# A change to a kernel

A Trainium2 kernel in Tile. Each change is traced through the code before it is run; then its result is given, and at the end why.

## The inputs

From the reference program:

~~~python
D_MODEL = 1024
BATCH = 1
SEQ = 128
DEPTH = 4
DEC_BATCH = 1
DEC_SEQ = 512
PAST_LEN = 128
GRID_W = 64
N_MIXERS = 3
LAYER_KIND = tuple(l % N_MIXERS for l in range(DEPTH))
LAYER_SLOT = tuple(LAYER_KIND[:l].count(LAYER_KIND[l]) for l in range(DEPTH))
N_DIFF = LAYER_KIND.count(0)
N_RET = LAYER_KIND.count(1)
N_HGRN = LAYER_KIND.count(2)
DA_HEADS = 8
DA_HEAD_DIM = 64
DA_V_DIM = 2 * DA_HEAD_DIM
DA_WIDTH = DA_HEADS * DA_V_DIM
DA_QK = 2 * DA_HEADS * DA_HEAD_DIM
DA_IN = 2 * DA_QK + 2 * DA_WIDTH
ROPE_BASE = 10000.0
Q_BLOCK = 128
RET_HEADS = 8
RET_DK = 128
RET_DV = 256
RET_WIDTH = RET_HEADS * RET_DV
RET_QK = RET_HEADS * RET_DK
RET_IN = 2 * RET_QK + 2 * RET_WIDTH
HG_HEADS = 8
HG_DK = 128
HG_DV = D_MODEL // HG_HEADS
HG_F = HG_HEADS * HG_DK
HG_WIDTH = HG_HEADS * HG_DV
HG_IN = 3 * HG_F + 2 * HG_WIDTH
CHUNK = 64
EPS = 1e-6
kernel_name = 'hybrid_diff_ret_hgrn2_prefix_denoise_step'
_drawn_inputs = setup_inputs
def setup_inputs(seed: int = 0) -> dict:
    key = jax.random.key(seed)
    ks = jax.random.split(key, 24)
    f32 = jnp.float32
    D = D_MODEL
    def nrm(k, shape, s):
        return jax.random.normal(k, shape, f32) * s
    ret_base = jnp.asarray(np.log(2.0 ** (-5.0 - np.arange(RET_HEADS))), dtype=f32)
    return {
        'x_prompt': nrm(ks[0], (BATCH, SEQ, D), 1.0),
        'x_sample': nrm(ks[1], (DEC_BATCH, DEC_SEQ, D), 1.0),
        'cache_k': nrm(ks[2], (DEC_BATCH, N_DIFF, PAST_LEN, 2 * DA_HEADS, DA_HEAD_DIM), 1.0),
        'cache_v': nrm(ks[3], (DEC_BATCH, N_DIFF, PAST_LEN, DA_HEADS, DA_V_DIM), 1.0),
        'state_ret': nrm(ks[4], (DEC_BATCH, N_RET, 2, RET_HEADS, RET_DK, RET_DV), 0.5),
        'state_hgrn': nrm(ks[5], (DEC_BATCH, N_HGRN, 2, HG_HEADS, HG_DK, HG_DV), 0.5),
        'c': nrm(ks[6], (DEC_BATCH, D), 1.0),
        'c_ctx': nrm(ks[7], (D,), 1.0),
        'w_mod': nrm(ks[8], (DEPTH, D, 3 * D), 0.5 * D ** -0.5),
        'b_mod': nrm(ks[9], (DEPTH, 3 * D), 0.02),
        'g_pre': 1.0 + nrm(ks[10], (DEPTH, D), 0.05),
        'g_post': 1.0 + nrm(ks[11], (DEPTH, D), 0.05),
        'da_w_in': nrm(ks[12], (N_DIFF, D, DA_IN), D ** -0.5),
        'da_w_out': nrm(ks[13], (N_DIFF, DA_WIDTH, D), DA_WIDTH ** -0.5),
        'da_lambda': nrm(ks[14], (N_DIFF, 4, DA_HEAD_DIM), 0.1),
        'da_subln': 1.0 + nrm(ks[15], (N_DIFF, DA_V_DIM), 0.05),
        'ret_w_in': nrm(ks[16], (N_RET, D, RET_IN), D ** -0.5),
        'ret_w_out': nrm(ks[17], (N_RET, RET_WIDTH, D), RET_WIDTH ** -0.5),
        'ret_decay': ret_base + nrm(ks[18], (N_RET, 2, RET_HEADS), 0.05),
        'hg_w_in': nrm(ks[19], (N_HGRN, D, HG_IN), D ** -0.5),
        'hg_w_out': nrm(ks[20], (N_HGRN, HG_WIDTH, D), HG_WIDTH ** -0.5),
        'hg_lb': nrm(ks[21], (2, DEPTH, HG_F), 0.1),
        'hg_norm': 1.0 + nrm(ks[22], (N_HGRN, HG_DV), 0.05),
    }
def setup_inputs(seed=0):
    import zlib
    import numpy as np
    out = dict(_drawn_inputs(seed))
    spreads = {}
    factors = {'state_hgrn': 8.0, 'da_subln': 2.859, 'hg_norm': 4.673}
    for name, (base, spread) in spreads.items():
        noise = np.random.default_rng([zlib.crc32(name.encode()), seed]).standard_normal(out[name].shape)
        drawn = base * np.exp(spread * noise) if base else spread * noise
        out[name] = jnp.asarray(drawn.astype(out[name].dtype))
    for name, factor in factors.items():
        out[name] = (out[name] * factor).astype(out[name].dtype)
    return out
~~~

## The kernel

This version passes the check below. Parts that the changes do not touch are left out, as marked.

~~~python
import math
import types
from contextlib import ExitStack
import numpy as np
import concourse.bass as bass
import concourse.tile as tile
from concourse import mybir
from concourse._compat import with_exitstack
F32 = mybir.dt.float32
F32R = mybir.dt.float32r
U8 = mybir.dt.uint8
U32 = mybir.dt.uint32
# ... lines 13 to 17 left out
P = 128
D = 1024
KT = 8
NS = 512
NP = 128
NT = 5
HEADS = 8
KINDS = (0, 1, 2, 0)
SLOTS = (0, 0, 0, 1)
EPS = 1e-6
# ... lines 28 to 36 stand in the diff
    cols, where = [], {}
    def put(name, a):
        a = np.asarray(a, np.float32).reshape(P, -1)
        where[name] = (sum(c.shape[1] for c in cols), a.shape[1])
        cols.append(a)
    put("ident", np.eye(P))
    t = np.arange(NS)
# ... lines 44 to 55 left out
    tt = np.arange(128)
# ... lines 57 to 65 left out
class Net:
    def __init__(self, ctx, tc, t):
# ... lines 68 to 70 left out
        self.wp = pool("wp", bufs=2)
        self.mp = pool("mp", bufs=1)
        self.dp = pool("dp", bufs=1, space=DRAM)
        self.pp = pool("pp", bufs=1, space=PSUM)
        self.mods, self.modr, self.modp = {}, [], None
        self.mod_owed, self.mod_row = 0, 0
# ... lines 77 to 82 left out
        return self.pp.tile(shape or [P, 2, 512], F32, tag="two", bufs=2, name="two")
    def one(self, shape=None):
        return self.pp.tile(shape or [P, 512], F32, tag="one", bufs=4, name="one")
    def lo(self, out, full, hi, eng=None):
        (eng or self.nc.gpsimd).tensor_tensor(out=out, in0=full, in1=hi.bitcast(F32), op=ALU.subtract)
    def piece(self, src, kn, n, pool=None, eng=None):
        nc = self.nc
        pool = pool or self.wp
        raw = self.wp.tile([P, kn, n], F32, tag="raw", name="raw")
        nc.sync.dma_start(raw, src.rearrange("(k p) n -> p k n", p=P))
        hi = pool.tile([P, kn, n], F32R, tag="whi", bufs=4, name="whi")
        lo = pool.tile([P, kn, n], F32R, tag="wlo", bufs=4, name="wlo")
        nc.scalar.activation(hi, raw, AF.Copy)
        self.lo(lo, raw, hi, eng)
# ... lines 97 to 99 left out
    def unit(self, ps, t0, n, ws, ks=range(KT), first=True, last=True):
        mm = self.nc.tensor.matmul
        for tt in range(t0, t0 + n):
            out = ps[:, tt - t0, :]
            for k in ks:
                wh, wl = ws[k // 4]
                xh, xl = (a[:, k, TOK[tt]:TOK[tt] + 128] for a in (self.hh, self.hl))
                mm(out, xh, wh[:, k % 4, :], start=(first and k == ks[0]), stop=False)
# ... lines 108 to 110 left out
                    yield 1.3
    def proj_a(self, w, c0, use, first=None):
        units = UNITS
        if first is None:
            ws = self.weights(w, c0)
        else:
            ws, done = self.first[first]
            for tr, ps in done:
                use(tr, ps)
            units = ()
            yield from self.mod_next()
        for t0, n in units:
            ps = self.one([P, n, 256])
            yield from self.unit(ps, t0, n, ws)
            if t0 == 2:
                yield from self.mod_next()
            use(slice(t0, t0 + n), ps)
    def proj_b(self, w, c0, use):
        nc = self.nc
        wh, wl = self.piece(w[:, c0:c0 + 128], 8, 128)
        for j in range(2):
            ps = self.one([P, 320])
            c = slice(j * 320, j * 320 + 320)
            for k in range(KT):
                nc.tensor.matmul(ps, wh[:, k, :], self.hh[:, k, c], start=(k == 0), stop=False)
                nc.tensor.matmul(ps, wh[:, k, :], self.hl[:, k, c], start=False, stop=False)
                nc.tensor.matmul(ps, wl[:, k, :], self.hh[:, k, c], start=False, stop=(k == KT - 1))
                if k % 2 == 1:
                    yield 0.8
                if k == 5:
                    yield from self.mod_next()
            use(j, ps)
    def weave(self, main, fill, span, room):
        scale = room / span
        owed = 0.0
        for wait in main:
            owed += wait * scale
            while owed > 0:
                got = next(fill, None)
                if got is None:
                    owed = 0.0
                    break
                owed -= got
        for _ in fill:
            pass
    def setup(self, sp):
        nc, t, cp = self.nc, self.t, self.cp
        rows = sp.tile([96, 4, P], F32, name="rows")
        nc.scalar.dma_start(rows[0:8, 0, :], t["c"].rearrange("b (r p) -> (b r) p", p=P))
        self.ident = self.const(cp, "ident")
        nc.scalar.dma_start(rows[8:16, 0, :], t["c_ctx"].rearrange("(r p) -> r p", p=P))
        nc.scalar.dma_start(rows[:, 1, :], t["b_mod"].rearrange("l (r p) -> (l r) p", p=P))
        nc.scalar.dma_start(rows[0:32, 2, :], t["g_pre"].rearrange("l (r p) -> (l r) p", p=P))
        nc.scalar.dma_start(rows[32:64, 2, :], t["g_post"].rearrange("l (r p) -> (l r) p", p=P))
        nc.scalar.dma_start(rows[0:64, 3, :], t["hg_lb"].rearrange("d l (r p) -> (d l r) p", p=P))
# ... lines 166 to 169 left out
        self.smod = cp.tile([P, KT, 32], F32, name="smod")
        nc.vector.memset(self.smod, 0.0)
        par = cp.tile([P, 240], F32, name="par")
        pt = self.one()
        nc.tensor.transpose(pt[:, 0:16], rows[:16, 0, :], self.ident[:16, :16])
# ... lines 175 to 177 left out
        nc.vector.scalar_tensor_tensor(out=th, in0=th, scalar=1.0, in1=par[:, 0:16], op0=ALU.add, op1=ALU.mult)
        nc.vector.tensor_scalar(out=self.smod[:, :, 0:2], in0=th.rearrange("p (j k) -> p k j", j=2),
                                scalar1=0.5, scalar2=None, op0=ALU.mult)
        pt = self.one()
        for i, n, o in ((1, 96, 0), (2, 64, 96), (3, 64, 160)):
            nc.tensor.transpose(pt[:, o:o + n], rows[:n, i, :], self.ident[:n, :n])
        nc.vector.tensor_copy(par[:, 16:240], pt[:, 0:224])
        self.bmodT = par[:, 16:112].rearrange("p (l r) -> p l r", l=4)
        self.gpre = par[:, 112:144].rearrange("p (l r) -> p l r", l=4)
        self.gpost = par[:, 144:176].rearrange("p (l r) -> p l r", l=4)
        self.lbl = par[:, 176:240].rearrange("p (d l r) -> p d l r", d=2, l=4)
# ... lines 189 to 196 stand in the diff
        if self.modp is None:
            return
        l, b, acc = self.modp
# ... lines 200 to 217 stand in the diff
        while self.mod_owed >= 1 and self.modr:
# ... lines 219 to 250 stand in the diff
    def rstd(self, pool, ss, n, mean, mul=1.0, tag="rs", bufs=1, by=None):
        nc = self.nc
        m = pool.tile([P, n], F32, tag=tag + "m", bufs=bufs, name="ms")
        if by is None:
            nc.vector.tensor_scalar(out=m, in0=ss, scalar1=mul * mul / mean, scalar2=mul * mul * EPS, op0=ALU.mult, op1=ALU.add)
        else:
            nc.vector.tensor_tensor(out=m, in0=by, in1=by, op=ALU.mult)
            nc.vector.tensor_scalar(out=m, in0=m, scalar1=mean * EPS, scalar2=None, op0=ALU.mult)
            nc.vector.tensor_tensor(out=m, in0=m, in1=ss, op=ALU.add)
# ... lines 260 to 263 left out
    def pre(self, pool, xt, xh):
        nc = self.nc
        ss = pool.tile([P, 1], F32, tag="sx", bufs=2, name="sx")
        nc.scalar.activation(xh, xt, AF.Square, accum_out=ss)
        rs = self.rstd(pool, ss, 1, D, bufs=4)
        nc.scalar.activation(xh, xt, AF.Copy, scale=rs)
    def turn(self, pool, l, tt, xh):
        nc = self.nc
        mt = self.mods[l]
# ... lines 273 to 277 left out
        nc.vector.tensor_tensor(out=h, in0=pt, in1=mt[:, 8:16, v:v + 1].to_broadcast([P, KT, P]), op=ALU.mult)
        nc.vector.tensor_tensor(out=h, in0=h, in1=mt[:, 0:8, v:v + 1].to_broadcast([P, KT, P]), op=ALU.add)
        self.put_h(h, tt)
    def enter(self, l):
        kind = KINDS[l]
        w = self.w_in[kind][SLOTS[l]]
        chunks = [self.weights(w, c0) for c0 in FIRST[kind]]
        self.first = [(ws, []) for ws in chunks]
        def step(tt):
            if tt in (0, 2):
                for _, done in self.first:
                    done.append((slice(tt, tt + 2), self.one([P, 2, 256])))
            elif tt == 4:
                ps = self.two()
                for i, (_, done) in enumerate(self.first):
                    done.append((slice(4, 5), ps[:, i:i + 1, 0:256]))
            for ws, done in self.first:
                tr, ps = done[-1]
                for _ in self.unit(ps[:, tt - tr.start:tt - tr.start + 1, :], tt, 1, ws):
                    pass
        return step
    def put_h(self, src, tt, eng=None, k0=0):
        nc = self.nc
        hi, lo = (a[:, k0:k0 + src.shape[1], TOK[tt]:TOK[tt] + 128] for a in (self.hh, self.hl))
        nc.scalar.activation(hi, src, AF.Copy)
        self.lo(lo, src, hi, eng)
    def post(self, pool, yg, ssq, xt):
        nc = self.nc
        ss = pool.tile([P, 1], F32, tag="ss", bufs=2, name="ss")
        nc.vector.tensor_tensor(out=ss, in0=ssq[:, 0:1], in1=ssq[:, 1:2], op=ALU.add)
        rs = self.rstd(pool, ss, 1, D, bufs=4)
        nc.vector.scalar_tensor_tensor(out=xt, in0=yg, scalar=rs, in1=xt, op0=ALU.mult, op1=ALU.add)
    def y_to_h(self, y, tt, n=KT, m=4):
        nc = self.nc
        for k0 in range(0, n, m):
            ks = range(k0, min(n, k0 + m))
            pt = self.one([P, 4, P]) if m == 4 else self.two([P, 8, P])
# ... lines 315 to 318 left out
    def wide(self, w, c0, pool=None, eng=None):
        return [self.piece(w[i * 256:i * 256 + 256, c0:c0 + 512], 2, 512, pool, eng) for i in range(4)]
    def wide_unit(self, ps, tt, ws, ks, first=True, last=True):
        mm = self.nc.tensor.matmul
        for k in ks:
            wh, wl = (a[:, k % 2, :] for a in ws[k // 2])
            xh, xl = (a[:, k, TOK[tt]:TOK[tt] + 128] for a in (self.hh, self.hl))
            mm(ps, xh, wh, start=(first and k == ks[0]), stop=False)
            mm(ps, xh, wl, start=False, stop=False)
            mm(ps, xl, wh, start=False, stop=(last and k == ks[-1]))
            if k % 2 == 1 or k == ks[-1]:
                yield 1.3
    def tail(self, l, y, hold, st=None):
        w = self.w_out[KINDS[l]][SLOTS[l]]
        two = KINDS[l] == 1
        ys = [y[:, tt, :] for tt in range(NT)]
        if two:
            for tt, (tag, bufs, dt) in enumerate((("sg", 2, F32), ("vh", 2, F32R), ("vl", 2, F32R), ("mraw", 2, F32), ("mraw", 2, F32))):
                if tag == "mraw":
                    ys[tt] = self.wp.tile([P, 4, 256], dt, tag=tag, bufs=bufs, name="ys")
                else:
                    ys[tt] = st.mp.tile([P, NT, 256], dt, tag=tag, bufs=bufs, name="ys")[:, 0:4, :]
                ys[tt] = ys[tt].rearrange("p a b -> p (a b)").bitcast(F32)
                self.nc.sync.dma_start(ys[tt], self.y_dram[:, tt, :])
        for tt in range(NT):
            yield from self.y_to_h(ys[tt], tt, KT if two else 6)
        self.held = {}
        self.ow = self.wide(w[0:D, :], 0)
        for tt in range(hold):
            ps = self.held[tt] = self.one()
            yield from self.wide_unit(ps, tt, self.ow, range(KT if two else 6), last=False)
        if not two:
# ... lines 351 to 354 left out
            for tt in range(hold):
                yield from self.wide_unit(self.held[tt], tt, self.ow, (6,), False, False)
# ... lines 357 to 359 left out
        for tt in range(NT):
# ... lines 361 to 363 left out
    def out_layer(self, l, y):
        nc, tc = self.nc, self.tc
        last = l == self.depth - 1
        mt = self.mods[l]
        w = self.w_out[KINDS[l]][SLOTS[l]]
        two = KINDS[l] == 1
        held, ow = self.held, self.ow
        with tc.tile_pool(name=f"op{l}", bufs=1, reuse_waits="tile") as op:
            w1 = self.wide(w[0:D, :], 512, op, nc.vector) if two else None
            xt = []
            for tt in range(NT):
                xt.append(op.tile([P, D], F32, tag="xt", bufs=3, name="xt"))
                nc.sync.dma_start(xt[tt], self.x_in[tt])
            gb = op.tile([P, 2, D], F32, name="gb")
            ssq = op.tile([P, NT, 2], F32, name="ssq")
            yo = op.tile([P, NT, 2 if two else 1, 512], F32, name="yo")
            xh = {}
            def run(ps, tt, ws, ks=range(KT), first=True, last=True):
                for _ in self.wide_unit(ps, tt, ws, ks, first, last):
                    pass
            def gates():
                for v in range(2):
                    pt = self.two([P, KT, P])
                    for k in range(KT):
# ... lines 388 to 395 stand in the diff
                    ps = held.get(tt)
                    if ps is None:
                        ps = self.one() if tt < 4 else self.two()[:, 0, :]
                        run(ps, tt, ow, last=tt >= 3)
                        if tt < 3:
                            held[tt] = ps
                    if tt not in held:
                        nc.scalar.activation(yo[:, tt, 0, :], ps, AF.Copy)
                w0 = self.wide(w[D:2 * D, :], 0)
                for tt in range(NT):
                    ps = self.one()
# ... lines 407 to 410 left out
                    if tt > 0:
                        for _ in self.y_to_h(y[:, tt - 1, :], tt - 1, m=8):
                            pass
                w1 = self.wide(w[D:2 * D, :], 512, op, nc.vector)
                for tt in range(NT):
                    ps = held.get(tt)
                    if ps is None:
                        ps = self.one()
                        run(ps, tt, w0)
                        nc.vector.tensor_tensor(out=yo[:, tt, 0, :], in0=yo[:, tt, 0, :], in1=ps, op=ALU.add)
                        ps = yo[:, tt, 0, :]
                    else:
                        run(ps, tt, w0, first=False)
                    finish(tt, 0, ps, yo[:, tt, 0, :])
                    if tt == 0:
                        for _ in self.y_to_h(y[:, 4, :], 4, m=8):
                            pass
            else:
                gates()
                for tt in range(len(held), NT):
                    held[tt] = self.one() if tt < 4 else self.two()[:, 0, :]
                    run(held[tt], tt, ow, range(7 if tt < 4 else 6), last=False)
                self.y_col(y, 7)
                w1 = self.wide(w[0:D, :], 512, op, nc.vector)
# ... lines 435 to 440 left out
            for tt in range(NT):
                ps = self.one()
                run(ps, tt, w1)
                if two:
                    nc.vector.tensor_tensor(out=yo[:, tt, 1, :], in0=yo[:, tt, 1, :], in1=ps, op=ALU.add)
# ... lines 446 to 449 left out
                self.post(op, yg, ssq[:, tt, :], xt[tt])
# ... lines 451 to 461 left out
    def gate(self, pool, w, c0, sg, gain=None, first=None):
        nc = self.nc
        def use(tr, ps):
            o = sg[:, tr, :]
            nc.scalar.activation(o, ps, AF.Tanh, scale=0.5)
            nc.vector.scalar_tensor_tensor(out=o, in0=o, scalar=1.0, in1=ps, op0=ALU.add, op1=ALU.mult)
            if gain is not None:
                n = 2 * (tr.stop - tr.start)
                o = o.rearrange("p t (h e) -> p (t h) e", h=2)
                nc.gpsimd.tensor_tensor(out=o, in0=o, in1=gain.unsqueeze(1).to_broadcast([P, n, P]), op=ALU.mult)
        return self.proj_a(w, c0, use, first)
    def head_out(self, pool, o, o_p, n, sg, y, ss=None, by=None):
        nc = self.nc
        if ss is None:
# ... lines 476 to 479 left out
        for tt in range(NT):
            nc.vector.scalar_tensor_tensor(out=y[:, tt, :], in0=o[:, tt, :] if tt < 4 else o_p, scalar=rs[:, tt:tt + 1],
                                           in1=sg[:, tt, :], op0=ALU.mult, op1=ALU.mult)
    def square(self, pool, src, n, ss):
        sq = pool.tile([P, n], F32, tag="hsq", bufs=1, name="hsq")
        self.nc.scalar.activation(sq, src, AF.Square, accum_out=ss)
    def diff(self, l, y):
# ... lines 487 to 490 left out
        with tc.tile_pool(name=f"da{l}", bufs=2, reuse_waits="tile") as mp:
# ... lines 492 to 502 left out
            nc.vector.tensor_reduce(out=ls, in_=lp, axis=AX.X, op=ALU.add)
# ... lines 504 to 506 left out
            nc.vector.tensor_scalar(out=nlam, in0=nlam, scalar1=-lam_init, scalar2=None, op0=ALU.add)
            st = types.SimpleNamespace(mp=mp, w=w, j=j, cc=cc, cs=cs, sub=sub, nlam=nlam, v={}, sg={}, ck={}, q={}, k={})
            st.o, st.scored, st.done = {}, -1, -1
            self.mod_pool = mp
            for part in (("v", 0), ("g", 0), ("qk", 0)):
                for _ in self.diff_part(st, *part):
                    pass
            order = [("qk", 1), ("v", 1), ("qk", 2), ("g", 1), ("qk", 3), ("v", 2), ("qk", 4), ("g", 2), ("qk", 5),
                     ("v", 3), ("qk", 6), ("qk", 7), ("g", 3)]
            self.weave(self.diff_mix(st, y), self.stream(st, l, y, order, self.diff_part, 4), DA_SPAN, DA_ROOM)
            self.mod_finish()
    def stream(self, st, l, y, order, part, hold):
        st.ready = {("v", 0), ("g", 0), ("qk", 0)}
        for kind, i in order:
            while (st.scored < i - 2) if kind == "qk" else (st.done < 2 * i - 3):
                yield None
            yield from part(st, kind, i)
            st.ready.add((kind, i))
        yield from self.tail(l, y, hold, st)
    def diff_part(self, st, kind, p):
        nc, t, mp, w, j = self.nc, self.t, st.mp, st.w, st.j
        cols = slice(p * 256, p * 256 + 256)
        if kind == "v":
# ... lines 530 to 535 left out
            yield from self.proj_a(w, 2048 + p * 256, use, 0 if p == 0 else None)
        elif kind == "g":
            st.sg[p] = mp.tile([P, NT, 256], F32, tag="sg", name="sg")
            yield from self.gate(mp, w, 3072 + p * 256, st.sg[p], st.sub, 1 if p == 0 else None)
        else:
# ... lines 541 to 546 left out
            yield from self.rope(st, 1024 + h * 128, kh[:, 128:640], kl[:, 128:640], kp)
            pt = self.one([P, P])
# ... lines 549 to 557 left out
            yield from self.rope(st, h * 128, q[:, 0, :], q[:, 1, :], qp, 0.125)
# ... lines 559 to 562 left out
            pt = self.one([P, P])
# ... lines 564 to 568 left out
    def rope(self, st, c0, hi, lo, pr, scale=1.0):
        nc, mp = self.nc, st.mp
        def use(j, ps):
            src, c = samples(ps, j), slice(j * 256, j * 256 + 256)
            t1 = mp.tile([P, 256], F32, tag="t1", name="t1")
            nc.vector.tensor_tensor(out=t1, in0=src, in1=st.cc[:, c], op=ALU.mult)
            sh = mp.tile([P, 256], F32, tag="sh", name="sh")
            nc.vector.stream_shuffle(sh, src, SWAP)
            nc.scalar.activation(pr[:, j * 64:j * 64 + 64], prompts(ps, j), AF.Copy, scale=scale)
            nc.gpsimd.tensor_tensor(out=sh, in0=sh, in1=st.cs[:, c], op=ALU.mult)
            nc.vector.tensor_tensor(out=t1, in0=t1, in1=sh, op=ALU.add)
# ... lines 580 to 583 left out
    def diff_mix(self, st, y):
        nc, mp = self.nc, st.mp
        def scores(h, tt):
# ... lines 587 to 590 left out
            if tt < 4:
                for s in range(2):
                    rows = slice(64 * s, 64 * s + 64)
                    sc = self.two()
                    qc = slice(tt * 128, tt * 128 + 128)
                    for c in range(2):
                        kc = slice(c * 320, c * 320 + 320)
                        nc.tensor.matmul(sc[:, c, :320], qq[:, s, qc], kk[:, s, kc], start=True, stop=False)
                    for c in range(2):
                        kc = slice(c * 320, c * 320 + 320)
                        nc.tensor.matmul(sc[:, c, :320], qq[rows, s, qc], kl[rows, kc], start=False, stop=True)
                    nc.vector.tensor_reduce(out=nm[:, s:s + 1], in_=sc[:, :, :320], axis=AX.XY, op=ALU.max, negate=True)
                    pe = mp.tile([P, 2, 320], F32, tag="pe", bufs=4, name="pe")
                    nc.scalar.activation(pe, sc[:, :, :320], AF.Exp, bias=nm[:, s:s + 1], accum_out=sums[:, s:s + 1])
                    pr.append(pe.rearrange("p a b -> p (a b)"))
            else:
                sc = self.two()
                for s in range(2):
                    rows = slice(64 * s, 64 * s + 64)
                    nc.tensor.matmul(sc[:, s, :P], qp[rows, :], kp[rows, :], start=True, stop=True)
                nc.vector.tensor_reduce(out=nm, in_=sc[:, :, :P], axis=AX.X, op=ALU.max, negate=True)
                for s in range(2):
                    pe = mp.tile([P, P], F32, tag="pep", bufs=2, name="pep")
                    nc.scalar.activation(pe, sc[:, s, :P], AF.Exp, bias=nm[:, s:s + 1], accum_out=sums[:, s:s + 1])
# ... lines 615 to 622 left out
            at = mp.tile([P, 5, P], F32, tag="at", name="at")
            nc.scalar.activation(at[:, 0:n, :], pt[:, 0:n, :], AF.Copy)
            return pt, at
        def values(h, tt, pt, at):
            v32, ec = st.v[h // 2], slice(h % 2 * 128, h % 2 * 128 + 128)
# ... lines 628 to 630 left out
            o, ss, _ = st.o[h]
            nc.scalar.activation(o[:, tt, :], pt[:, 5, :], AF.Copy)
            self.square(mp, pt[:, 5, :], P, ss[:, tt:tt + 1])
        def need(*part):
            while part not in st.ready:
# ... lines 636 to 639 left out
        for n, (h, tt) in enumerate(todo + [(0, 0)]):
            if n < len(todo):
                if tt == 0:
                    yield from need("qk", h)
# ... lines 644 to 649 left out
            if n > 0:
# ... lines 651 to 653 left out
                yield from need("v", h // 2)
                values(h, tt, *pa)
                if tt == 4:
                    yield from need("g", h // 2)
                    (o, ss, sums), ec = st.o.pop(h), slice(h % 2 * 128, h % 2 * 128 + 128)
# ... lines 659 to 662 left out
    def combine(self, mp, pr, sums, nlam):
# ... lines 664 to 667 left out
        nc.vector.scalar_tensor_tensor(out=pr[1], in0=pr[1], scalar=rc, in1=pr[0], op0=ALU.mult, op1=ALU.add)
    def ret(self, l, y):
        nc, tc, t = self.nc, self.tc, self.t
        w = t["ret_w_in"][0]
        with tc.tile_pool(name=f"re{l}", bufs=1, reuse_waits="tile") as mp:
# ... lines 673 to 684 left out
            ts_(out=u, in0=e, scalar1=-1.0, scalar2=1.0, op0=ALU.mult, op1=ALU.add)
# ... lines 686 to 693 left out
            nc.vector.tensor_tensor(out=lgf, in0=lgf, in1=z, op=ALU.add)
            ts_(out=lgf, in0=lgf, scalar1=-1.0, scalar2=None, op0=ALU.mult)
            kd = mp.tile([P, 8, 6], F32, name="kd")
            for c0, c1, dr in ((0, 2, 0), (2, 4, 1), (4, 5, 0), (5, 6, 1)):
                n = c1 - c0
                nc.vector.tensor_tensor(out=kd[:, :, c0:c1], in0=rkd[:, c0:c1].unsqueeze(1).to_broadcast([P, 8, n]),
                                        in1=lg[:, dr, :].unsqueeze(2).to_broadcast([P, 8, n]), op=ALU.mult)
# ... lines 701 to 706 left out
            for _ in self.ret_proj(st, 0):
                pass
            for h in range(HEADS):
                fill = self.ret_proj(st, h + 1) if h < 7 else self.tail(l, y, 2, st)
                self.weave(self.ret_mix(st, h, y), fill, 12.0, 40.0 if h < 7 else 14.0)
    def split(self, mp, src, shape, tag, bufs=1, eng=None):
        hi = mp.tile(shape, F32R, tag=tag + "h", bufs=bufs, name=tag + "h")
        lo = mp.tile(shape, F32R, tag=tag + "l", bufs=bufs, name=tag + "l")
        self.nc.scalar.activation(hi, src, AF.Copy)
        self.lo(lo, src, hi, eng)
# ... lines 717 to 722 left out
    def ret_proj(self, st, h):
        nc, t, mp, w, lg = self.nc, self.t, st.mp, st.w, st.lg
# ... lines 725 to 738 left out
        yield from self.proj_a(w, 2048 + h * 256, use, 0 if h == 0 else None)
        if h == 0:
            yield from self.gate(mp, w, 4096, sg, None, 1)
# ... lines 742 to 746 left out
        nc.vector.scalar_tensor_tensor(out=tab, in0=st.rx, scalar=0.0, in1=tab, op0=ALU.is_equal, op1=ALU.add)
# ... lines 748 to 753 left out
        def use(j, ps):
            c = slice(j * 256, j * 256 + 256)
            src = samples(ps, j)
            nc.scalar.activation(hd.q[0][:, c], src, AF.Copy)
            self.lo(hd.q[1][:, c], src, hd.q[0][:, c], nc.vector)
            nc.vector.tensor_copy(qp[:, j * 64:j * 64 + 64], prompts(ps, j))
            for d in range(2):
                qd32 = mp.tile([P, 256], F32, tag="hsq", bufs=1, name="qd32")
                nc.vector.tensor_tensor(out=qd32, in0=src, in1=dq[:, d, :], op=ALU.mult)
                nc.scalar.activation(hd.qd[d][0][:, c], qd32, AF.Copy)
                self.lo(hd.qd[d][1][:, c], qd32, hd.qd[d][0][:, c])
        yield from self.proj_b(w, h * 128, use)
# ... lines 766 to 769 left out
        yield from self.proj_b(w, 1024 + h * 128, use)
        hd.k = self.split(mp, k32[:, 0:NS], [P, NS], "k")
        if h > 0:
            yield from self.gate(mp, w, 4096 + h * 256, sg)
    def ret_mix(self, st, h, y):
        nc, t, mp = self.nc, self.t, st.mp
# ... lines 776 to 799 left out
        pp = mp.tile([P, P], F32, tag="pp", name="pp")
# ... lines 801 to 820 left out
        nc.tensor.matmul(o_p, pp, vp, start=True, stop=True)
        for tt in range(4):
# ... lines 823 to 834 left out
    def hg(self, l, y):
        nc, tc, t = self.nc, self.tc, self.t
        w = t["hg_w_in"][0]
        with tc.tile_pool(name=f"hg{l}", bufs=1, reuse_waits="tile") as mp:
# ... lines 839 to 874 left out
            for _ in self.hg_proj(st, 0, plan):
                pass
# ... lines 877 to 881 left out
    def hg_proj(self, st, h, plan):
        nc, t, mp, w = self.nc, self.t, st.mp, st.w
        for kind, p in plan.get(h, ()):
            if kind == "i":
                iv = st.iv[p] = mp.tile([P, NT, 256], F32, tag="iv", bufs=2, name="iv")
                yield from self.proj_a(w, 3072 + p * 256, lambda tr, ps: nc.scalar.activation(iv[:, tr, :], ps, AF.Copy),
                                       0 if h == 0 else None)
            else:
                st.sg[p] = mp.tile([P, NT, 256], F32, tag="sg", bufs=2, name="sg")
                yield from self.gate(mp, w, 4096 + p * 256, st.sg[p], st.ng, 1 if h == 0 else None)
        hd = st.h[h] = types.SimpleNamespace(th=[])
        def halves(ps, j):
            return ((slice(j * 256, j * 256 + 256), samples(ps, j)), (slice(NS + j * 64, NS + j * 64 + 64), prompts(ps, j)))
        q = hd.q = mp.tile([P, 640], F32, tag="q", bufs=2, name="q")
        def use(j, ps):
            for c, u in halves(ps, j):
                nc.scalar.activation(q[:, c], u, AF.Tanh, scale=0.5)
                nc.vector.scalar_tensor_tensor(out=q[:, c], in0=q[:, c], scalar=1.0, in1=u, op0=ALU.add, op1=ALU.mult)
        yield from self.proj_b(w, h * 128, use)
        nc.vector.tensor_scalar(out=q, in0=q, scalar1=0.5, scalar2=None, op0=ALU.mult)
        for d in range(2):
# ... lines 903 to 907 left out
            yield from self.proj_b(w, 1024 + d * 1024 + h * 128, use)
    def hg_mix(self, st, h, y):
        nc, t, mp = self.nc, self.t, st.mp
# ... lines 911 to 913 left out
        ec = slice(m * 128, m * 128 + 128)
# ... lines 915 to 926 left out
        for d in range(2):
# ... lines 928 to 930 left out
            DV.tensor_scalar(out=k, in0=th, scalar1=nhs, scalar2=hs, op0=ALU.mult, op1=ALU.add)
# ... lines 932 to 934 left out
            if d == 0:
                DV.tensor_tensor_scan(c, rs, g, 0.0, op0=ALU.mult, op1=ALU.add)
                ref, mid, last = 32, 63, 127
            else:
                DV.tensor_tensor_scan(c[:, ::-1], rs, g[:, ::-1], 0.0, op0=ALU.mult, op1=ALU.add)
                ref, mid, last = 31, 64, 0
            dd = tmp()
            TT(DV, ch(dd), ch(c), ch(c)[:, :, ref:ref + 1].to_broadcast([P, 10, 64]), ALU.subtract)
# ... lines 943 to 949 left out
            TT(DV, bl(xx), bl(c), bl(c)[:, :, mid:mid + 1].to_broadcast([P, 5, P]), ALU.subtract)
            fx = tmp()
            kh = slice(0, 64) if d == 0 else slice(64, 128)
            qh = slice(64, 128) if d == 0 else slice(0, 64)
# ... lines 954 to 965 left out
            TT(PL, bl(ll), bl(c)[:, :, last:last + 1].to_broadcast([P, 5, P]), bl(c), ALU.subtract)
# ... lines 967 to 970 left out
            pt = self.one([P, 4, P])
# ... lines 972 to 977 left out
            us = self.one([P, 4, P])
# ... lines 979 to 981 left out
            for n, i in enumerate(order):
                b = blocks[i]
                DV.scalar_tensor_tensor(out=s32[:, 4 * d + n + 1, :], in0=s32[:, 4 * d + n, :], scalar=dl[:, b:b + 1],
                                        in1=us[:, i, :], op0=ALU.mult, op1=ALU.add)
# ... lines 986 to 992 left out
        gp = self.one([P, NT, 64])
        mm = nc.tensor.matmul
        A, B = slice(0, 64), slice(64, 128)
# ... lines 996 to 1007 left out
        for s, u in ((A, B), (B, A)):
            TT(PL, p1[s, :, s], f2[s], g2[s], ALU.add)
# ... lines 1010 to 1018 left out
    def start(self, src):
# ... lines 1020 to 1022 left out
        mt = self.mods[0] = self.cp.tile([P, 24, 2], F32, tag="modT", bufs=2, name="modT")
        with self.tc.tile_pool(name="in0", bufs=1, reuse_waits="tile") as ip:
            self.setup(ip)
            xt = [ip.tile([P, D], F32, name=f"x_{tt}") for tt in range(NT)]
            raw, ws = {}, {}
            def load(k):
                raw[k] = ip.tile([P, KT, 2, P], F32, tag="mraw2", bufs=4, name="mraw2")
                for i, c in enumerate((8 + k, k)):
                    nc.sync.dma_start(raw[k][:, :, i, :], t["w_mod"][0, :, c * 128:c * 128 + 128].rearrange("(k p) n -> p k n", p=P))
            def rows(i):
                rw = self.wp.tile([P, 2, 2, 256], F32, tag="raw", name="raw")
                for c in range(2):
                    nc.sync.dma_start(rw[:, :, c, :], w[i * 256:i * 256 + 256, cols[c]:cols[c] + 256].rearrange("(k p) n -> p k n", p=P))
                hi = self.wp.tile([P, 2, 2, 256], F32R, tag="whi", bufs=4, name="whi")
                lo = self.wp.tile([P, 2, 2, 256], F32R, tag="wlo", bufs=4, name="wlo")
# ... lines 1038 to 1041 left out
            nc.vector.tensor_scalar(out=b1, in0=self.bmodT[:, 0, 8:16], scalar1=1.0, scalar2=None, op0=ALU.add)
            last = self.two()
            ps = [self.one() for _ in range(4)] + [last[:, 0, :]]
            mps = last[:, 1, 0:256].rearrange("p (i n) -> p i n", i=2)
            mtr = last[:, 1, 256:512].rearrange("p (i n) -> p i n", i=2)
            def mod(k):
                for r in range(2):
                    for g in range(4):
                        mm(mps[32 * g:32 * g + 32], self.smod[:, r * 4 + g, :], raw[k][:, r * 4 + g], start=(r == 0), stop=(r == 1))
# ... lines 1051 to 1053 left out
            def mod_turn(k, row):
                for i in range(2):
                    tr(mtr[:, i, :], row[:, i, :], self.ident)
                m = ip.tile([P, 2, 2], F32, tag="mcol", bufs=2, name="mcol")
                nc.vector.tensor_reduce(out=m, in_=mtr.rearrange("p i (g j) -> p i j g", g=4)[:, :, 0:2, :], axis=AX.X, op=ALU.add)
                nc.vector.scalar_tensor_tensor(out=mt[:, 8 + k, :], in0=m[:, 0, :], scalar=b1[:, k:k + 1],
                                               in1=self.gpre[:, 0, k:k + 1].to_broadcast([P, 2]), op0=ALU.add, op1=ALU.mult)
                nc.vector.tensor_scalar(out=mt[:, k, :], in0=m[:, 1, :], scalar1=self.bmodT[:, 0, k:k + 1], scalar2=None, op0=ALU.add)
            def turn(k):
# ... lines 1063 to 1066 left out
                for v, cut in ((0, lambda a: a[:, 0:768].rearrange("p (a b) -> p a b", a=2)[:, :, 0:256]), (1, lambda a: a[:, 256:384])):
                    nc.vector.tensor_scalar(out=cut(h), in0=cut(pt), scalar1=mt[:, 8 + k, v:v + 1], scalar2=mt[:, k, v:v + 1],
                                            op0=ALU.mult, op1=ALU.add)
# ... lines 1070 to 1079 left out
            for tt in range(NT):
                nc.sync.dma_start(xt[tt], src[tt])
            load(1)
            rows(0)
# ... lines 1084 to 1086 left out
            mod_turn(0, row)
            junk = ip.tile([P, D], F32, name="junk")
            for tt in range(NT):
                ss = ip.tile([P, 1], F32, tag="sx", bufs=5, name="sx")
                nc.scalar.activation(junk, xt[tt], AF.Square, accum_out=ss)
# ... lines 1092 to 1095 left out
            mod_turn(1, row)
            for k in range(KT):
# ... lines 1098 to 1101 left out
                if k % 2 == 0 and k + 2 < KT:
                    rows(k // 2 + 1)
# ... lines 1104 to 1106 left out
                if k + 2 < KT:
                    mod_turn(k + 2, row)
                prod(k, (2, 3, 4))
        cut = lambda i: [(slice(tt, tt + 1), ps[tt].rearrange("p (c n) -> p c n", c=2)[:, i:i + 1, :]) for tt in range(NT)]
        self.first = [(None, cut(i)) for i in range(2)]
# ... lines 1112 to 1116 left out
    def layers(self, depth):
# ... lines 1118 to 1121 left out
        src = [xs[i * 128:i * 128 + 128, :] for i in range(4)] + [xp]
# ... lines 1123 to 1125 left out
        self.w_out = {0: t["da_w_out"], 1: t["ret_w_out"], 2: t["hg_w_out"]}
        self.modq = []
        self.start(src)
        self.x_in = src
        for l in range(depth):
            kind = KINDS[l]
            if l == depth - 1:
# ... lines 1133 to 1141 stand in the diff
                self.mod_load()
            if kind == 1:
                self.y_dram = self.dp.tile([P, NT, D], F32, name="y_dram")
            with tc.tile_pool(name=f"y{l}", bufs=1, reuse_waits="tile") as yp_:
                y = yp_.tile([P, NT, D], F32, name="y")
                (self.diff, self.ret, self.hg)[kind](l, y)
                self.mod_finish()
                self.out_layer(l, y)
            self.x_in = self.x_out
_INS = ['x_prompt', 'x_sample', 'cache_k', 'cache_v', 'state_ret', 'state_hgrn', 'c', 'c_ctx', 'w_mod', 'b_mod',
        'g_pre', 'g_post', 'da_w_in', 'da_w_out', 'da_lambda', 'da_subln', 'ret_w_in', 'ret_w_out', 'ret_decay',
        'hg_w_in', 'hg_w_out', 'hg_lb', 'hg_norm']
_OUTS = [('y_prompt', (1, 128, 1024)), ('y_sample', (1, 512, 1024)), ('new_k', (1, 2, 128, 16, 64)),
         ('new_v', (1, 2, 128, 8, 128)), ('new_r', (1, 1, 2, 8, 128, 256)), ('new_h', (1, 1, 2, 8, 128, 128))]
@with_exitstack
def tile_net(ctx, tc, t, depth=4):
    Net(ctx, tc, t).run(depth)
def kernel(**inputs):
    import concourse.bacc as _bacc
    from concourse.bass_utils import run_bass_kernel_spmd as _run
    nc = _bacc.Bacc("TRN2", target_bir_lowering=False, num_devices=1)
    arrays, t = {}, {}
    for name in _INS:
        a = np.ascontiguousarray(inputs[name])
        arrays[f"in_{name}"] = a
        t[name] = nc.dram_tensor(f"in_{name}", a.shape, mybir.dt.from_np(a.dtype), kind="ExternalInput").ap()
    arrays["consts"] = CONSTS
    t["consts"] = nc.dram_tensor("consts", CONSTS.shape, F32, kind="ExternalInput").ap()
    for name, shape in _OUTS:
        t[name] = nc.dram_tensor(f"out_{name}", shape, F32, kind="ExternalOutput").ap()
# ... lines 1172 to 1174 left out
    return tuple(r.results[0][f"out_{name}"] for name, _ in _OUTS)
~~~

## The check

Each version is built for the chip and then run in the instruction-level simulator with its race detector on. The run must end, and the outputs must be finite and agree with the reference within bounds. A version can fail by a data race, a semaphore race, a deadlock, NaN or inf, wrong values, a read of memory that it has not written, or a refusal by the build. The simulator fills memory that was never written with NaN and refuses most reads of bytes that still belong to an earlier tile. Tile gives a tile its slot at its first write; tiles of one tag take their slots in the order in which the code first writes them, while other ready work may be reordered; a deadlock over slots is found when the kernel is built.

## Change 1, to the kernel above

~~~diff
--- before.py
+++ after.py
@@ -28,9 +28,9 @@
 GUESS = 0.677 * 2.0 ** 63
 SWAP = [i ^ 1 for i in range(32)]
 UNITS = ((0, 2), (2, 2), (4, 1))
-DA_SPAN, DA_ROOM = 200.0, 205.0
+DA_SPAN, DA_ROOM = 200.0, 195.0
 FIRST = {0: (2048, 3072), 1: (2048, 4096), 2: (3072, 4096)}
-PACE = (1.4, 1.2, 1.0)
+PACE = (2.8, 2.4, 2.0)
 TOK = (0, 128, 384, 512, 256)
 def _consts():
     p = np.arange(P)
@@ -189,8 +189,8 @@
     def mod_load(self):
         if self.modq:
             l, b, i = self.modq.pop(0)
-            raw = self.wp.tile([P, 2, 512], F32, tag="mraw", bufs=2, name="mraw")
-            self.nc.sync.dma_start(raw, self.t["w_mod"][l, i * 256:i * 256 + 256, b * 512:b * 512 + 512].rearrange("(k p) n -> p k n", p=P))
+            raw = self.wp.tile([P, 4, 256], F32, tag="mraw", bufs=2, name="mraw")
+            self.nc.sync.dma_start(raw, self.t["w_mod"][l, i * 512:i * 512 + 512, b * 256:b * 256 + 256].rearrange("(k p) n -> p k n", p=P))
             self.modr.append((l, b, i, raw))
     def mod_turn(self):
         nc = self.nc
@@ -200,18 +200,19 @@
         self.modp = None
         if b == 0:
             self.mods[l] = self.cp.tile([P, 24, 2], F32, tag="modT", bufs=2, name="modT")
-        mt = self.mods[l]
-        ps = self.one([P, 4, 2])
-        for c in range(4):
+        ps = self.one([P, 2, 2])
+        for c in range(2):
             for j in range(2):
                 nc.tensor.matmul(ps[:, c, j:j + 1], acc[:, j, c * 128:c * 128 + 128], self.ones, start=True, stop=True)
-        r = slice(4 * b, 4 * b + 4)
-        nc.vector.tensor_tensor(out=mt[:, r, :], in0=ps, in1=self.bmodT[:, l, r].unsqueeze(2).to_broadcast([P, 4, 2]), op=ALU.add)
-        if b in (2, 3):
-            nc.vector.tensor_scalar(out=mt[:, r, :], in0=mt[:, r, :], scalar1=1.0, scalar2=None, op0=ALU.add)
-        if b > 1:
-            g = (self.gpre if b < 4 else self.gpost)[:, l, b % 2 * 4:b % 2 * 4 + 4]
-            nc.vector.tensor_tensor(out=mt[:, r, :], in0=mt[:, r, :], in1=g.unsqueeze(2).to_broadcast([P, 4, 2]), op=ALU.mult)
+        r = slice(2 * b, 2 * b + 2)
+        m = self.mods[l][:, r, :]
+        wide = lambda a: a.unsqueeze(2).to_broadcast([P, 2, 2])
+        nc.vector.tensor_tensor(out=m, in0=ps, in1=wide(self.bmodT[:, l, r]), op=ALU.add)
+        if 4 <= b < 8:
+            nc.vector.tensor_scalar(out=m, in0=m, scalar1=1.0, scalar2=None, op0=ALU.add)
+        if b >= 4:
+            g = (self.gpre if b < 8 else self.gpost)[:, l, b % 4 * 2:b % 4 * 2 + 2]
+            nc.vector.tensor_tensor(out=m, in0=m, in1=wide(g), op=ALU.mult)
     def mod_next(self, share=None):
         nc = self.nc
         self.mod_owed += self.mod_pace if share is None else share
@@ -219,32 +220,31 @@
             self.mod_owed -= 1
             l, b, i, raw = self.modr[0]
             k = self.mod_row
-            if i == k == 0:
-                self.mod_turn()
-                self.macc = self.mp.tile([P, 2, 512], F32, tag="macc", name="macc")
             first = i == k == 0
+            if first:
+                self.macc = self.mp.tile([P, 2, 256], F32, tag="macc", bufs=2, name="macc")
             part = self.macc if first else None
             if self.mod_pool is not None and not first:
-                part = self.mod_pool.tile([P, 2, 512], F32, tag="mpart", bufs=1, name="mpart")
+                part = self.mod_pool.tile([P, 2, 256], F32, tag="mpart", bufs=2, name="mpart")
             for j in range(2):
-                m, c = self.macc[:, j, :], self.smod[:, 2 * i + k, j:j + 1]
+                m, c = self.macc[:, j, :], self.smod[:, 4 * i + k, j:j + 1]
                 if part is not None:
                     nc.scalar.activation(part[:, j, :], raw[:, k, :], AF.Copy, scale=c)
                 else:
                     nc.vector.scalar_tensor_tensor(out=m, in0=raw[:, k, :], scalar=c, in1=m, op0=ALU.mult, op1=ALU.add)
             if self.mod_pool is not None and not first:
                 nc.gpsimd.tensor_tensor(out=self.macc, in0=self.macc, in1=part, op=ALU.add)
-            self.mod_row = 1 - k
-            if k == 1:
+            if 4 * i + k == 5:
+                self.mod_turn()
+            self.mod_row = (k + 1) % 4
+            if k == 3:
                 self.modr.pop(0)
-                if i == 3:
+                if i == 1:
                     self.modp = (l, b, self.macc)
                 self.mod_load()
-            yield 0.1
-        if not self.modr:
-            self.mod_turn()
+            yield 0.05
     def mod_finish(self):
-        for _ in self.mod_next(100):
+        for _ in self.mod_next(200):
             pass
         self.mod_turn()
         self.mod_owed = 0
@@ -388,8 +388,8 @@
                         nc.tensor.transpose(pt[:, k, :], mt[:, 16 + k, v:v + 1].to_broadcast([P, P]), self.ident)
                     nc.scalar.activation(gb[:, v, :], pt.rearrange("p k f -> p (k f)"), AF.Copy)
             def finish(tt, c, src, out):
-                junk = self.mp.tile([P, 2, 512], F32, tag="macc", name="junk")
-                nc.scalar.activation(junk[:, c, :], src, AF.Square, accum_out=ssq[:, tt, c:c + 1])
+                junk = self.mp.tile([P, 512], F32, tag="macc", bufs=2, name="junk")
+                nc.scalar.activation(junk, src, AF.Square, accum_out=ssq[:, tt, c:c + 1])
                 nc.vector.tensor_tensor(out=out, in0=src, in1=gb[:, 0 if tt < 4 else 1, c * 512:c * 512 + 512], op=ALU.mult)
             if two:
                 for tt in range(NT):
@@ -1133,9 +1133,9 @@
                 self.x_out = dst
             else:
                 self.x_out = [self.dp.tile([P, D], F32, tag=f"x{l}_{tt}", name=f"x{l}_{tt}") for tt in range(NT)]
-            self.modq += [(l, b, i) for b in (4, 5) for i in range(4)]
+            self.modq += [(l, b, i) for b in range(8, 12) for i in range(2)]
             if l + 1 < depth:
-                self.modq += [(l + 1, b, i) for b in range(4) for i in range(4)]
+                self.modq += [(l + 1, b, i) for b in range(8) for i in range(2)]
             self.mod_pace, self.mod_pool = PACE[kind], None
             if not self.modr:
                 self.mod_load()
~~~

### Trace

1. The diff, hunk by hunk.
 - Constants: `DA_ROOM` 205 to 195; `PACE` doubled.
 - `mod_load`: `mraw` tile becomes [P,4,256], still 4096 bytes; `w_mod` slice is 512 rows by 256 columns.
 - `mod_turn`: PSUM tile from `self.one([P, 2, 2])`, two column groups, `r = slice(2*b, 2*b+2)`, bias, +1 and gain by new b ranges.
 - `mod_next`: `macc` and `mpart` become [P,2,256] with bufs=2; `smod` index 4*i+k; `mod_turn` moves to `4 * i + k == 5`; the trailing `if not self.modr: self.mod_turn()` goes.
 - `mod_finish`: share 200.
 - `finish`: `junk` is [P,512], tag `macc`, bufs=2.
 - `layers`: queue of b in 8..11 for l, then 0..7 for l+1, i in 0..1.

2. Is every weight covered once? i is 0 or 1 and k is 0..3, so 4*i+k runs 0..7, the eight row tiles of `smod`. Columns b*256 for b 0..11 reach 3072, the width of `w_mod`. Rows of `mt`: b=0 gives 0:2, b=7 gives 14:16, b=11 gives 22:24. The old +1 covered rows 8..15; the new 4<=b<8 covers 8..15. Gain index `b % 4 * 2`: b=4 gives 0:2, b=7 gives 6:8, b=8 gives 0:2, b=11 gives 6:8. The values agree with the old arithmetic.

3. Do the raw buffers rotate? Two loads stand ahead at a layer's start, and each pop comes after the reads of k=3, followed by one load. Steps per layer are 12*2*4 = 96 (32 in the last). `mod_finish` adds 200, above 96. In `ret`, `tail` takes `mraw` slots; all steps are done by then: six calls a head over eight heads give 48 calls, and 48*2.4 = 115.2, above 96. The old count was 57.6 against 48, the same ratio. The raw slots are free in time.

4. Does `macc` survive until its turn? Block n sets `modp` at 4*i+k = 7. Block n+1 writes the second slot at step 0 and turns block n at step 5. Block n+2 then takes the slot of block n. Two slots suffice. Bytes: 2*2048 against the old 4096, and `mpart` likewise 2*2048 against 4096, so there is no growth.

5. Early in a layer, `first` tiles hold PSUM `one` slots (all four in layer 0, through `ps` of `start`). Can `mod_turn` want a fifth there? In the first block `modp` is None, since `mod_finish` or the initial value left it so, and `mod_turn` returns. The v part runs two steps on 2.8; its step 5 is not reached before the g part uses the tiles. Closed.

6. When is the final block of a layer turned? In layer 3 the queue is b = 8, 9, 10, 11. Block 9 turns 8, block 10 turns 9, block 11 turns 10 at its step 5. At step 7 of block 11 the code sets `self.modp = (l, b, self.macc)`, and the queue is empty. Before, `if not self.modr: self.mod_turn()` at the end of the same `mod_next` turned it at once, inside a projection. That call is removed. No later block reaches step 5, so only the `self.mod_turn()` inside `mod_finish` turns block 11.

7. Where does `mod_finish` stand? In `diff` it follows `self.weave(...)`, which drains the fill with `for _ in fill: pass`. The fill is `stream(..., 4)`, whose end is `yield from self.tail(l, y, hold, st)` with hold = 4. The tail runs `for tt in range(hold): ps = self.held[tt] = self.one()` and starts `wide_unit(..., last=False)` for tt = 0, 1, 2, 3. Tag `one` has bufs=4. After the tail all four slots belong to `held[0..3]`, which are still accumulating: k=7 is not in them, as `self.y_col(y, 7)` is called only in `out_layer`. So the slots are still live.

8. `mod_turn` now calls `ps = self.one([P, 2, 2])`, a fifth `one` tile. Its first write is the matmul on `acc`, which needs a slot released by a reader of `held`. Could reordered ready work release one? The held tiles end in `out_layer`: a last matmul, then `finish(tt, 0, ...)`, whose multiplication reads `src` with `gb[:, 0 if tt < 4 else 1, ...]`. The exact lines between `w1 = self.wide(...)` and the second column half are left out, but `finish` is the consumer of a first-half accumulator, as the `two` branch prints it.

9. Follow `gb`. `gates()` transposes `mt[:, 16 + k, v:v + 1]` for k = 0..7, so it reads rows 16..23 of `mods[3]`. Rows 22 and 23 are written only by the turn of b=11. The cycle in layer 3 is: turn of b=11 needs a `one` slot; a slot needs `finish` on a held tile; `finish` needs `gb`; `gb` needs `gates`; `gates` needs rows 22:24 from the turn of b=11. No reordering breaks it, since each link is a data or slot dependency.

10. Layer 0 compared: its last block is b=7 of layer 1, writing `mods[1]` rows 14:16, which `gates` of layer 0 does not read. Reordering might free a slot there, with `junk` using the other `macc` slot. So layer 0 alone is not decisive; layer 3 is. In `ret` the tail holds only 2 of 4, so its late turn finds a slot.

11. Did the previous code avoid this? Diff layers make 40 calls of `mod_next` (v and g four each, 32 in `proj_b`), and 40*1.4 = 56 exceeds 48, so the queue emptied and the trailing turn ran before the tail. `mod_finish` then found `modp` None and asked for no PSUM. The new order makes that request with all four slots held.

12. Weighing: arithmetic, SBUF space and weight rotation close. The late turn against four held accumulators forms a closed wait in the last layer, on any schedule. The forecast is a deadlock over PSUM slots of tag `one`, found when the kernel is built.

Verdict before the run: it deadlocks (chance of passing: 4 in 100).

### Result

The version deadlocked.

~~~text
DeadlockException: Deadlock detected!
Tile mraw_5774 (needed by I-5775, InstDMACopy from kernel.py::193) is waiting for a slot of tag 'mraw' (without tag= or offset=, a tile's tag is its name) of pool 'wp' (bufs=2); all of that tag's slots are held by mraw_5699, mraw_5701.
Tile one_4999 (needed by I-5000, InstMatmult from kernel.py::206) is waiting for a slot of tag 'one' (without tag= or offset=, a tile's tag is its name) of pool 'pp' (bufs=4); all of that tag's slots are held by one_4764, one_4791, one_4847, one_4895.
Tile xt_5017 (needed by I-5018, InstDMACopy from kernel.py::376) is waiting for a slot of tag 'xt' (without tag= or offset=, a tile's tag is its name) of pool 'op0' (bufs=3); all of that tag's slots are held by xt_5011, xt_5013, xt_5015.
Tile raw_5140 (needed by I-5141, InstDMACopy from kernel.py::92) is waiting for a slot of tag 'raw' (without tag= or offset=, a tile's tag is its name) of pool 'wp' (bufs=2); all of that tag's slots are held by raw_5128, raw_5134.
Tile whi_5130 (needed by I-5132, InstActivation from kernel.py::95) is waiting for a slot of tag 'whi' (without tag= or offset=, a tile's tag is its name) of pool 'wp' (bufs=4); all of that tag's slots are held by whi_4742, whi_4748, whi_4754, whi_4760.
If the tiles on a line above must be live at the same time, raise bufs= for their tag or give some of them another tag.
  line 1172, in kernel: with tile.TileContext(nc, schedule_with_timeline_sim=True) as tc:
~~~

## Trying a fix

Steps 6 to 8 and 11 found it: one_4999, the matmul of line 206, is the late turn, refused while one_4764, one_4791, one_4847 and one_4895 are `held`. The name `op0` in the xt line puts the stop in layer 0, which step 10 called undecided.

~~~diff
--- before.py
+++ after.py
@@ -244,4 +244,6 @@
                 self.mod_load()
             yield 0.05
+        if not self.modr:
+            self.mod_turn()
     def mod_finish(self):
         for _ in self.mod_next(200):
~~~

The last block is turned in the `mod_next` that empties `modr`: at 2.8 a call, 96 steps end at call 35 of 40, in qk 6, before the tail. `ret` ends at call 40 of 48, and `hg` needs 48 of likely 56. `mod_finish` then asks for no slot. The turn at step 5 stays. Tile sizes do not change. The remaining risk is a later fault that the layer 0 stop hid. Chance of passing: 88 in 100.

The patched version passed the check.

The run confirms that the patch cures the fault in the simulator, with the patched version not run on a chip. The try's count for `ret` is one call short: the floating-point value of 2.4 lies just below 2.4, so 40 calls give 95 steps and the last one falls in call 41 of 48. It restores one dropped statement and keeps the rest of the change. Given up is the delay of the last block's turn to a later point: its matmuls again follow its own last step. `mod_finish` in `diff` still stands behind the tail, so a pace of 2.4 or less there would leave steps, and the turn, to it again.

## Why change 1 failed

The deciding rule, from the check's statement on Tile, is that a tile takes a slot of its tag at its first write, so a request made while open accumulators hold all four must wait for one of them to end. Before the change, 40 calls at 1.4 gave 56 against 48 steps, and the trailing turn ran before the tail. Why the accumulators of layer 0 cannot end first is not settled.

On a chip. The build stops while the instructions are being ordered, so no program exists and nothing reaches a chip.

The trace in hindsight. The forecast of a deadlock was right; its place was only partly right. Steps 7, 8 and 11 decided it and hold.

Step 10 is false where it says "So layer 0 alone is not decisive; layer 3 is", and step 12 places the closed wait "in the last layer": the build was already stuck in layer 0. Step 9's cycle through rows 22:24 was not reached and cannot explain layer 0. Step 8 rested on left-out lines for the consumer. The result shows that reordering freed no slot in layer 0, but not why. The patched version bears out that the time of the turn was the fault.

To carry over. When a change delays the last step of a side computation that takes a PSUM tile, count the slots of that tag held by open accumulators at its new place, in every layer, and do not count on reordering to free one.
